# A change to a kernel

A Trainium2 kernel in raw Bass. Each change is traced through the code before it is run; then its result is given, and at the end why.

## The inputs

From the reference program:

~~~python
D_MODEL = 1024
BATCH = 1
SEQ = 512
DEPTH = 2
HEAD_DIM = 64
PLE_DIM = 256
GRID_W = 64
ROPE_THETA = 10000.0
RMS_EPS = 1e-6
D_FF = 2816
A_HEADS = 12
A_KV_HEADS = 4
A_GROUP = A_HEADS // A_KV_HEADS
A_RADIUS = 128
B_PAIRS = ((128, 1), (512, 4), (2048, 16))
B_SLOTS = 4
B_HEADS = B_SLOTS * len(B_PAIRS)
C_HEADS = D_MODEL // HEAD_DIM
NA_KH = 8
NA_KW = 16
A_Q = A_HEADS * HEAD_DIM
A_KV = A_KV_HEADS * HEAD_DIM
B_W = B_HEADS * HEAD_DIM
AB_IN = A_Q + 2 * A_KV + 3 * B_W
AB_OUT = A_Q + B_SLOTS * HEAD_DIM
C_IN = 3 * C_HEADS * HEAD_DIM
C_OUT = C_HEADS * HEAD_DIM
N_EVEN = (DEPTH + 1) // 2
N_ODD = DEPTH // 2
NEG_INF = -1e30
DEPTH_2 = 1
EPS = 1e-6
D_MIX = D_MODEL
HG_HEADS = 4
HG_DK = 128
HG_DV = 128
HG_WIDTH = HG_HEADS * HG_DV
HG_CHUNK = 64
NSA_HEADS = 8
NSA_KV_GROUPS = 2
NSA_HD = 64
NSA_WIDTH = NSA_HEADS * NSA_HD
NSA_KV = NSA_KV_GROUPS * NSA_HD
CMP_BLOCK = 32
CMP_STRIDE = 16
CMP_HIDDEN = 256
SEL_BLOCK = 64
N_SEL = 16
WINDOW = 512
Q_BLOCK = 128
TOP_K = 8
def setup_inputs(seed=0):
    out = dict(first_inputs(seed))
    for name, value in second_inputs(seed + 1).items():
        if name != "x":
            out[name + "_2"] = value
    return out
def setup_inputs(seed=0):
    import zlib
    import numpy as np
    out = dict(_drawn_inputs(seed))
    spreads = {}
    factors = {'sink_a': 56.32,
     'norm1_g_2': 2.969,
     'hg_norm_g_2': 16.467,
     'cmp_pos_k_2': 8.0,
     'cmp_b1_k_2': 60.97,
     'cmp_pos_v_2': 14.085,
     'cmp_b1_v_2': 64.0,
     'final_g_2': 7.93,
     'norm2_g_2': 4.7,
     'router_bias_2': 3.366}
    for name, (base, spread) in spreads.items():
        noise = np.random.default_rng([zlib.crc32(name.encode()), seed]).standard_normal(out[name].shape)
        drawn = base * np.exp(spread * noise) if base else spread * noise
        out[name] = __import__('jax').numpy.asarray(drawn.astype(out[name].dtype))
    for name, factor in factors.items():
        out[name] = (out[name] * factor).astype(out[name].dtype)
    return out
~~~

## The kernel

This version passes the check below. Parts that the changes do not touch are left out, as marked.

~~~python
from contextlib import ExitStack, contextmanager
import numpy as np
import concourse.bass as bass
from concourse import mybir
ALU = mybir.AluOpType
ACT = mybir.ActivationFunctionType
AX = mybir.AxisListType
F32 = mybir.dt.float32
F32R = mybir.dt.float32r
I32 = mybir.dt.int32
P = 128
T = 512
TT = T // P
D = 1024
# ... lines 15 to 17 left out
HD = 64
# ... lines 19 to 22 left out
N_EXP = 64
EXP_H = 256
TOP_K = 8
MAX_BLOCKS = T * TOP_K // P + N_EXP
MIN_BLOCKS = T * TOP_K // P
NS = 3
SCMAX = 384 + 512 + 512
ROUTED_SCALE = 2.5
HG_SCALE = 128 ** -0.5
N_CMP = (T - 32) // 16 + 1
GELU_C = 2.0 * (2.0 / np.pi) ** 0.5
A_PAIRS = [(0, 3), (1, 4), (2, 5), (6, 9), (7, 10), (8, 11)]
N_PAIRS = [(0, 4), (1, 5), (2, 6), (3, 7)]
# ... lines 36 to 69 left out
        self.eng, self.sem, self.n, self.turn = eng, sem, 0, None
# ... lines 71 to 86 left out
def block_kernel(nc, dr, out, stop_at=None):
    with ExitStack() as ctx:
        def sb(name, n):
            return ctx.enter_context(nc.sbuf_tensor(name, [P, n], F32))
        def sem(name):
            return ctx.enter_context(nc.semaphore(name))
        def tiles(ap, n):
            return ap.rearrange("p (a n) -> p a n", n=n)
# ... lines 95 to 97 left out
        xn_buf = sb("xn_buf", KD * T)
# ... lines 99 to 103 left out
        big = sb("big", 16384)
        s_buf = sb("s_buf", NS * SCMAX)
        pt_buf = sb("pt_buf", 2 * SCMAX)
        assert 2 * NF * T <= 16384 + NS * SCMAX + 2 * SCMAX
        mask = sb("mask", 3072)
        rot = sb("rot", 2 * T)
        eye = sb("eye", P)
# ... lines 111 to 113 left out
        sil_buf = sb("sil_buf", 2 * T)
# ... lines 115 to 118 left out
        small = sb("small", 512)
        cols = sb("cols", NCOL)
        mod = sb("mod", 64)
        ps_t = ctx.enter_context(nc.psum_tensor("ps", [P, 8 * T], F32))
        h, xn, mixed = tiles(h_buf[:, :], T), tiles(xn_buf[:, :], T), tiles(mixed_buf[:, :], T)
# ... lines 124 to 128 left out
        ps = tiles(ps_t[:, :], T)
# ... lines 130 to 139 left out
        def col(name):
            a, n = COLS[name]
            return cols[:, a:a + n]
# ... lines 143 to 161 left out
        ada = {n: sem(f"ada_{n}") for n in ("c", "used", "ps", "read")}
# ... lines 163 to 211 left out
        def plan_c():
# ... lines 213 to 215 left out
            for p in range(8):
                for t in range(TT):
                    lo, b = C_LO[t], 2 * (len(units) % 2)
                    slot = len(units) // 2 % 3
                    units.append(dict(
                        mms=[(b + hf, 0, 256, q[64 * hf:64 * hf + 64, p, t * P:t * P + P], kk[64 * hf:64 * hf + 64, p, lo:lo + 256])
# ... lines 222 to 225 left out
                        chunks=[(hf, c * P, v[:, lo // 64 + 2 * c, (2 * p + hf) * HD:(2 * p + hf + 1) * HD])
                                for c in range(2) for hf in range(2)],
                        pair=p, t=t))
            return units
        R_HQ, R_HF, R_HG = 0, 4 * T, 8 * T
        R_NQ, R_NR, R_KCV, R_KSW = 12 * T, 16 * T, 20 * T, 22 * T
        R_VI = 24 * T
        R_VSW = R_VI + TT * T
# ... lines 234 to 239 stand in the diff
        def plan_n():
# ... lines 241 to 261 stand in the diff
        at = pairs = 0
        copies, owner = {"act": 0, "dve": 0}, []
        def piece(eng):
            copies[eng] += 1
            owner.append((eng, copies[eng]))
            return len(owner) - 1, eng, copies[eng]
        for name, units in (("ab", plan_ab()), ("c", plan_c())):
            for j in range(len(units) + 1):
                if j < len(units):
# ... lines 271 to 273 left out
                    un["pieces"] = [(*piece("dve" if (j % 2 == 1 if n == 4 else k == 1) else "act"), 4 * k, min(4 * k + 4, n))
                                    for k in range((n + 3) // 4)]
                if j > 0 and units[j - 1]["last"]:
                    units[j - 1]["spread"] = piece("act")
# ... lines 278 to 287 stand in the diff
        negm_p, den_p, rden_p = ([small[:, a + 8 * j:a + 8 * j + 8] for j in range(2)] for a in (128, 144, 168))
# ... lines 289 to 300 stand in the diff
        cm = {n: sem(f"cm_{n}") for n in ("blk", "g1", "th", "hid", "kv")}
        rt = {n: sem(f"rt_{n}") for n in ("lg", "sig")}
        moe = {n: sem(f"moe_{n}") for n in ("sil", "hid", "dn", "sh")}
# ... lines 304 to 325 left out
        o_out = [sem(f"o_out{s}") for s in range(2)]
        ROWS = 12
# ... lines 328 to 344 left out
        rows = [big[:, r * D:(r + 1) * D] for r in range(ROWS)]
# ... lines 346 to 349 left out
        before, iota_t = mask[:, 0:P], mask[:, P:P + T]
# ... lines 351 to 370 left out
        def each_unit(eng, phase, part, work=None):
# ... lines 372 to 377 left out
            def turn(i, last):
                for j in range(step):
                    if not last or j + 2 < step:
                        part(phase, i, step, j + 2, floats((j + 2) % step))
                    if work is not None:
                        work(i, j)
# ... lines 384 to 392 left out
        def _(sp):
# ... lines 394 to 424 left out
            def stream_down(phase):
                with sp.Fori(0, KD // 2) as i:
                    for j in range(6):
# ... lines 428 to 430 left out
                        sp.dma_start(stage[j % 2][:, 0:n], dr[phase][bass.ds(2 * i + j // 3, 1), :, a:a + n].rearrange(
                            "a p n -> p (a n)")).then_inc(loaded[j % 2], 16)
                        if phase in ADA_PART and j >= 2:
# ... lines 434 to 443 stand in the diff
                    stream(f"gu_{l}_{k}")
                    stream_down(f"down_{l}_{k}")
                elif st.startswith("ple"):
                    l = st[-1]
                    sp.wait_ge(h_ready, NORM_H[f"ple_{l}"])
                    sp.dma_start(p_buf, dr["pT"][int(l), :, :]).then_inc(p_in, 16)
                    stream(f"pg_{l}")
# ... lines 451 to 457 stand in the diff
                    def bias(n):
                        sp.dma_start(mask[:, n % 3 * D:(n % 3 + 1) * D], dr["rpb"][n, :, :]).then_inc(c_bias_in[n % 3], 16)
                    stream("in_c")
                    sp.wait_ge(h_ready, H_AT["mix_0"])
                    sp.wait_ge(ada["ps"], 12)
# ... lines 463 to 472 left out
                    for n in range(3, 16):
                        sp.wait_ge(fo["sc_read"], 2 * (FOLDED["c"]["at"] + 2 * (n - 2)))
                        bias(n)
                    others("out_c")
                elif st == "mix_2":
                    stream("in_2")
# ... lines 479 to 486 stand in the diff
                    sp.wait_ge(h_ready, H_AT["mix_2"])
                    sp.dma_start(mask[:, 0:709], dr["mask_m"]).then_inc(tab["const_in"], 16)
                    others("shared")
                    sp.wait_ge(tab["tok_sb"], TT)
                    sp.dma_start(dr["tok"].rearrange("(t p) n -> p t n", p=P), tok).then_inc(tab["tok_out"], 16)
# ... lines 492 to 549 left out
        def _(pe):
# ... lines 551 to 643 left out
            def folded(name):
# ... lines 645 to 651 left out
                for i in range(len(units) + 3):
# ... lines 653 to 670 left out
                    if i >= 3:
# ... lines 672 to 682 left out
                            last = nc.tensor.matmul(ps[64 * hf:64 * hf + 64, 6 + un["pair"] % 2, un["t"] * P:un["t"] * P + P], v,
                                                    pt_part[j % 2][:, c * P:c * P + P], start=(c < 2), stop=(c >= nk - 2))
                        last.then_inc(fo["pv"], 1)
                        if un["last"]:
                            k = un["spread"][0]
                            pe.wait_ge(fo["rden"], n + 1)
                            bank_free(k)
                            for t in range(TT):
                                for hf in range(2):
                                    rd = rden_p[un["pair"] % 2][:, 4 * hf + t:4 * hf + t + 1].to_broadcast([P, HD])
                                    last = nc.tensor.matmul(ps[64 * hf:64 * hf + 64, 4 + k % 2, t * P:t * P + P], rd, eye[:, :],
# ... lines 694 to 733 stand in the diff
                def values(i):
                    hd, lv = i // 8, i % 8
                    pe.wait_ge(hg["mul"], i + 1)
                    if lv == 0 and hd >= 2:
                        pe.wait_ge(hg["o_out"], hd - 1)
# ... lines 739 to 775 left out
            def compress():
# ... lines 777 to 791 left out
                for kv in range(2):
                    pe.wait_ge(cm["hid"], kv + 1)
                    w2 = tiles(col("w2k" if kv == 0 else "w2v"), HD)
                    hb = s_buf[:, 2048 + kv * 128:2048 + kv * 128 + 124].rearrange("p (j n) -> p j n", j=2)
# ... lines 796 to 805 stand in the diff
                    for k in range(KD):
                        if t == 0:
# ... lines 808 to 895 left out
                pe.sem_inc(bk["dn"], 1)
# ... lines 897 to 930 left out
            for st in STAGES:
# ... lines 932 to 965 left out
                elif st == "mix_2":
                    norm_sum("first")
                    norm_sum("norm1")
                    dense("in_2", "norm1")
# ... lines 970 to 976 stand in the diff
                    router()
# ... lines 978 to 988 left out
        def _(act):
# ... lines 990 to 1022 left out
            def operand(k, *ready, shift=None):
                act.wait_ge(*ready)
                if shift is None:
                    ins = nc.scalar.activation(x_hi[:, k, :], mixed[:, k, :], ACT.Copy)
                else:
                    ins = nc.scalar.activation(x_hi[:, k, :], mixed[:, k, :], ACT.Identity, bias=shift[:, k:k + 1])
                ins.then_inc(x_hi_ready, 1)
            def ffn(st):
# ... lines 1031 to 1033 left out
                def work(i, j):
# ... lines 1035 to 1038 left out
                    else:
                        act.wait_ge(evac_done, i * 2 + (U + 4))
                        nc.scalar.activation(hid_buf[:, bass.ds(i * T, T)], tmp[:, 0, :], ACT.Copy).then_inc(hid_hi_ready, 1)
                weights(f"gu_{l}_{k}", work)
                if st == "ffn1_0":
                    nc.scalar.activation(mod[:, 56:64], col("c"), ACT.Silu).then_inc(ada["c"], 1)
                weights(f"down_{l}_{k}")
            def folded(name):
# ... lines 1047 to 1052 stand in the diff
                        negm, den = negm_p[un["pair"] % 2], den_p[un["pair"] % 2]
                        for hf in range(2):
                            k = 4 * hf + un["t"]
                            act.wait_ge(fo["sc_read"], 2 * (at + i) + hf + 1)
                            if hf == 0 and un["first"] and n >= 2:
                                act.wait_ge(fo["rden"], n - 1)
                            width = sum(m[2] for m in un["masks"][hf])
                            p = s_part[i % 3][:, 768 * hf:768 * hf + width]
                            nc.scalar.activation(p, p, ACT.Exp, scale=-1.0, bias=negm[:, k:k + 1], accum_out=den[:, k:k + 1]
                                                 ).then_inc(fo["exps"], 1)
                        if un["last"] and un["sinks"] is not None:
                            if un["pair"] > 0:
                                act.wait_ge(fo["rden"], n)
                            for hf in range(2):
                                sink = un["sinks"][hf]
# ... lines 1068 to 1122 stand in the diff
                nc.scalar.activation(z, z, ACT.Sigmoid).then_inc(hg["sig"], 1)
                nc.scalar.activation(big[:, R_HG:R_NQ], big[:, R_HG:R_NQ], ACT.Silu).then_inc(hg["sig"], 1)
                gt = big[:, R_GATE:R_GATE + TT * 24]
# ... lines 1126 to 1159 left out
            for st in STAGES:
# ... lines 1161 to 1191 left out
                elif st == "mix_2":
# ... lines 1193 to 1199 left out
                    nc.scalar.activation(small[:, 64:72], small[:, 64:72], ACT.Exp).then_inc(hg["lbe"], 1)
                    hgrn_gates()
                    for kv in range(2):
                        act.wait_ge(cm["th"], kv + 1)
# ... lines 1204 to 1212 stand in the diff
                elif st == "moe":
                    def h_tokens(t):
                        act.wait_ge(tab["xt_ps"], t + 1)
                        b = 2 + 2 * (t % 2)
                        nc.scalar.activation(x_tok[:, t, :], ps_t[:, b * T:b * T + D], ACT.Copy).then_inc(tab["xt_sb"], 1)
# ... lines 1218 to 1276 left out
                    def evacuate(s, i):
                        act.wait_ge(bk["dn"], i * 2 + (s + 2))
                        act.wait_ge(o_out[s], i * 16 + 16)
                        b = 4 + 2 * s
                        nc.scalar.activation(o_sb[s], ps_t[:, b * T:b * T + D], ACT.Copy).then_inc(bk["oev"], 1)
# ... lines 1282 to 1379 left out
        def _(dve):
# ... lines 1381 to 1402 left out
            def operand(name, shift=None):
                for k in range(KD):
                    dve.wait_ge(x_hi_ready, PART_AT[name] + k + 1)
                    hi = x_hi[:, k, :].bitcast(F32)
                    if shift is None:
                        ins = nc.vector.tensor_tensor(x_lo[:, k, :], mixed[:, k, :], hi, ALU.subtract)
                    else:
                        ins = nc.vector.scalar_tensor_tensor(out=x_lo[:, k, :], in0=mixed[:, k, :], scalar=shift[:, k:k + 1],
                                                             in1=hi, op0=ALU.add, op1=ALU.subtract)
                    ins.then_inc(x_ready, 1)
# ... lines 1413 to 1495 left out
            def folded(name):
# ... lines 1497 to 1500 left out
                    link(nc.vector.tensor_scalar(nsink, col("sink"), -1.0, None, ALU.mult))
                for i in range(len(units) + 5):
# ... lines 1503 to 1545 left out
                    if i >= 5 and units[i - 5]["last"]:
# ... lines 1547 to 1551 left out
                            m = by_column(m)
                        elif un["pair"] >= 6:
# ... lines 1554 to 1615 stand in the diff
                    blk = s_buf[:, kv * 1024:kv * 1024 + 992].rearrange("p (l g c) -> p g c l", l=16, g=2)
                    src = big[:, R_KCV + kv * T:R_KCV + (kv + 1) * T]
                    for g in range(2):
                        for par in range(2):
                            for half in range(2):
                                r = slice(64 * g, 64 * g + 64)
                                tk = src[r, 16 * half:16 * half + 16 * N_CMP].rearrange("p (c m q) -> p c m q", m=8, q=2)
# ... lines 1623 to 1627 left out
            def compress():
# ... lines 1629 to 1641 left out
                for kv in range(2):
                    x1 = s_buf[:, 2048 + kv * 128:2048 + kv * 128 + 124]
                    t3 = s_buf[:, 2304 + kv * 128:2304 + kv * 128 + 124]
# ... lines 1645 to 1654 stand in the diff
                lg = col("lb")
                m = small[:, 72:76]
                link(nc.vector.tensor_tensor(m, lg[:, 0:4], lg[:, 4:8], ALU.max))
                nc.vector.tensor_tensor(lbs[:, 0:4], lg[:, 0:4], m, ALU.subtract)
                nc.vector.tensor_tensor(lbs[:, 4:8], lg[:, 4:8], m, ALU.subtract).then_inc(hg["lbe"], 1)
# ... lines 1660 to 1902 left out
                        nc.vector.tensor_tensor(y, y, rows[n % ROWS], ALU.add).then_inc(fin["row"], 1)
                        dve.wait_ge(fin["row"], n + 1)
                    link(nc.vector.tensor_tensor(y, y, g2_row, ALU.mult))
                    nc.vector.tensor_tensor(y, y, x_tok[:, t, :], ALU.add).then_inc(fin["sum"], 1)
# ... lines 1907 to 1913 left out
            for st in STAGES:
# ... lines 1915 to 1944 left out
                    dve.sem_inc(FOLDED["ab"]["qkv"], 1)
# ... lines 1946 to 1959 left out
                elif st == "mix_2":
# ... lines 1961 to 1973 left out
                    for k in range(4):
                        dve.wait_ge(units_done, U + k + 1)
                        src = ps[:, k % 2, :]
# ... lines 1977 to 1984 left out
                    compress_blocks()
                    hgrn_gates()
# ... lines 1987 to 1996 stand in the diff
                    norm("norm2", xn)
# ... lines 1998 to 2005 left out
def _halves(w):
    n, _, cols = (u := _units(w, 256)).shape
# ... lines 2008 to 2013 left out
    q, kk = np.arange(P)[:, None], np.arange(896)[None, :]
# ... lines 2015 to 2018 left out
    step = 4 * (ki - qi)
    mask_ab = np.concatenate(
        [where(np.abs(near) <= 128)] + [where(np.abs(step + d) <= 64) for d in range(-3, 4)]
        + [where(np.abs(step) <= 256), where((np.abs(step) <= 1024) & (step % 16 == 0))], axis=1)
# ... lines 2023 to 2032 left out
    mask_n = np.concatenate([causal, where(cmp_ok).reshape(P, TT * 32)], axis=1)
    mask_n = np.concatenate([mask_n, (np.arange(P) >= 31).astype(np.float32)[:, None]], axis=1)
# ... lines 2035 to 2037 left out
        half = 64 >> lv
# ... lines 2039 to 2049 left out
    return dict(mask_ab=mask_ab, mask_c=mask_c, mask_n=mask_n, mask_h=mask_h, mask_m=mask_m, rot=rot,
                eye=np.eye(P, dtype=np.float32))
# ... lines 2052 to 2077 left out
    bias = []
# ... lines 2079 to 2084 left out
    hq, hf, hi, hgt, nq, kc, vc, ks, vs, kw, vw, ng = np.split(
        f("w_in_2")[0], np.cumsum([512] * 5 + [128] * 6).tolist(), axis=1)
# ... lines 2087 to 2094 left out
    gu, dn = f("w_exp_gu_2")[0], f("w_exp_dn_2")[0]
# ... lines 2096 to 2113 left out
def _program(nc, arrays, stop_at=None):
    dr = {n: nc.dram_tensor(f"in_{n}", a.shape, F32, kind="ExternalInput").ap() for n, a in arrays.items()}
    dr["tok"] = nc.dram_tensor("tokens", [T, D], F32, kind="Internal").ap()
    dr["slots"] = nc.dram_tensor("slot_rows", [MAX_BLOCKS, P, D], I32, kind="Internal").ap()
    dr["block_e"] = nc.dram_tensor("block_experts", [1, P], I32, kind="Internal").ap()
# ... lines 2119 to 2128 left out
~~~

## The check

Each version is built for the chip and then run in the instruction-level simulator with its race detector on. The run must end, and the outputs must be finite and agree with the reference within bounds. A version can fail by a data race, a semaphore race, a deadlock, NaN or inf, wrong values, a read of memory that it has not written, or a refusal by the build. The simulator fills memory that was never written with NaN and refuses most reads of bytes that still belong to an earlier tile.

## Change 1, to the kernel above

~~~diff
--- before.py
+++ after.py
@@ -234,6 +234,7 @@
         R_GATE = R_VSW + TT * 256
         R_KCMP = R_GATE + TT * 24
         R_VCMP = R_KCMP + 32
+        N_MASK = 1024
         gates = tiles(big[:, R_GATE:R_GATE + TT * 24], 24)
         kcmp = big[:, R_KCMP:R_KCMP + 32]
         vcmp = tiles(big[:, R_VCMP:R_VCMP + 2 * HD], HD)
@@ -241,21 +242,17 @@
             q, qr = tiles(big[:, R_NQ:R_NR], T), tiles(big[:, R_NR:R_KCV], T)
             kk = tiles(big[:, R_KSW:R_VI], T)
             v = tiles(big[:, R_VSW:R_GATE], 256)
+            rows = [slice(64 * hf, 64 * hf + 64) for hf in range(2)]
             units = []
             for p in range(4):
-                for hf in range(2):
-                    r = slice(64 * hf, 64 * hf + 64)
-                    for t in range(TT):
-                        n = (t + 1) * P
-                        segs = [(qr[r, p, t * P:t * P + P], kk[r, 0, 0:n], mask[:, 384 - t * P:512], 0, n),
-                                (qr[r, p, t * P:t * P + P], kk[r, 1, 0:n], mask[:, 384 - t * P:512], n, n),
-                                (q[r, p, t * P:t * P + P], kcmp[r, :], mask[:, 512 + 32 * t:544 + 32 * t], 2 * n, 32)]
-                        chunks = [(g, g * n + c * P, P, v[:, c, g * P + hf * HD:g * P + hf * HD + HD])
-                                  for g in range(2) for c in range(t + 1)]
-                        chunks.append((2, 2 * n, 32, vcmp[0:32, hf, :]))
-                        units.append(dict(segs=segs, groups=[(0, n), (n, n), (2 * n, 32)], sink=None, chunks=chunks,
-                                          gate=3 * N_PAIRS[p][hf], pair=p, out=4 + p, half=hf, t=t,
-                                          last=hf == 1 and t == TT - 1, first=hf == 0 and t == 0))
+                for t in range(TT):
+                    n, tk = (t + 1) * P, slice(t * P, t * P + P)
+                    units.append(dict(
+                        mms=[(2 * g + hf, n, qr[rows[hf], p, tk], kk[rows[hf], g, 0:n]) for g in range(2) for hf in range(2)],
+                        mask=mask[:, N_MASK + 384 - t * P:N_MASK + 512], n=n, pair=p, t=t, first=t == 0, last=t == TT - 1,
+                        chunks=[(hf, T * (2 * g + hf) + c * P, v[:, c, g * P + hf * HD:g * P + hf * HD + HD])
+                                for c in range(t + 1) for g in range(2) for hf in range(2)],
+                        cmp=[(hf, q[rows[hf], p, tk], kcmp[rows[hf], :], (p * TT + t) * 32) for hf in range(2)]))
             return units
         FOLDED = {}
         fo = {n: sem(f"fo_{n}") for n in ("sc_ready", "sc_read", "exps", "pt_ready", "pts_act", "pts_dve", "pv", "out", "es", "rden")}
@@ -278,10 +275,23 @@
             FOLDED[name] = dict(units=units, at=at, pairs=pairs, mask_in=sem(f"{name}_mask_in"), qkv=sem(f"{name}_qkv"))
             at += len(units)
             pairs += units[-1]["pair"] + 1
-        att = {n: sem(f"att_{n}") for n in ("sc_ready", "sc_read", "negm", "exps", "probs", "pt_ready", "pts", "pv", "out")}
-        ATT = {"n": dict(att, units=plan_n(), at=0, pairs=0, mask_in=sem("n_mask_in"), qkv=sem("n_qkv"), sc=(0,), pt=(3,))}
+        att = {n: sem(f"att_{n}") for n in ("mask_in", "qkv", "sc_ready", "sc_read", "exps", "probs", "pt_ready", "pts", "pv", "out",
+                                            "c_ready", "c_less", "c_exp", "c_probs")}
+        n_units, C_AT, turns_n = plan_n(), 3, 0
+        for j, un in enumerate(n_units):
+            un["pieces"] = list(range(turns_n, turns_n + un["t"] + 1))
+            turns_n += un["t"] + 1
+            if j == C_AT:
+                c_pieces = [turns_n, turns_n + 1]
+                turns_n += 2
         es_ready = sem("es_ready")
         spread_at = [un["spread"][0] for f in FOLDED.values() for un in f["units"] if un["last"]]
+        n_s = [xn_buf[:, 0:2048], xn_buf[:, 2048:4096], s_buf[:, 0:2048]]
+        n_pt = [pt_buf[:, 0:2048], s_buf[:, 2048:4096]]
+        n_neg, n_den = ([small[:, a + 4 * j:a + 4 * j + 4] for j in range(2)] for a in (0, 8))
+        n_rden, n_fac = small[:, 16:20], small[:, 24:28]
+        c_p, c_pt = mask[:, 1792:2816], sil_buf[:, :]
+        c_max, c_den, c_fac = small[:, 328:360], small[:, 360:392], small[:, 392:424]
         s_part = [xn_buf[:, 0:1536], xn_buf[:, 1536:3072], s_buf[:, 0:1536]]
         pt_part = [pt_buf[:, 0:1536], s_buf[:, 1536:3072]]
         v_shifted = sem("v_shifted")
@@ -289,12 +299,6 @@
         es_p, nsink = small[:, 160:168], small[:, 184:196]
         r_sb = acc[:, :]
         c_bias_in = [sem(f"c_bias_in{s}") for s in range(3)]
-        mx = small[:, 0:8]
-        negm = small[:, 8:16]
-        den = small[:, 16:24]
-        es = small[:, 24:26]
-        fac = small[:, 32:40]
-        rden = small[:, 40:48]
         p_in, p_upper, p_parted = sem("p_in"), sem("p_upper"), sem("p_parted")
         hg = {n: sem(f"hg_{n}") for n in ("mask_in", "sig", "ln_in", "ln", "diff", "e", "ql", "kl", "qk", "mul", "pv",
                                           "ex", "kx", "x_ps", "x_sb", "o_sq", "o_sum", "o_std", "o_out", "lbe")}
@@ -434,10 +438,6 @@
                             if j == 2:
                                 sp.wait_ge(units_done, BASE[phase][0])
                             load_ada(ADA_PART[phase], i, j - 2)
-            def att_mask(name, ap, n, after=None):
-                if after is not None:
-                    sp.wait_ge(*after)
-                sp.dma_start(mask[:, 0:n], dr[ap]).then_inc((ATT if name == "n" else FOLDED)[name]["mask_in"], 16)
             for st in STAGES:
                 if st.startswith("ffn"):
                     l, k = st[-1], int(st[3]) - 1
@@ -451,7 +451,8 @@
                     stream(f"pp_{l}")
                 elif st == "mix_0":
                     stream("in_ab")
-                    att_mask("ab", "mask_ab", 1536, (ada["ps"], 4))
+                    sp.wait_ge(ada["ps"], 4)
+                    sp.dma_start(mask[:, 0:1536], dr["mask_ab"]).then_inc(FOLDED["ab"]["mask_in"], 16)
                     stream("v_ab")
                     stream("out_ab")
                 elif st == "mix_1":
@@ -479,8 +480,8 @@
                     stream("tok_2")
                     sp.wait_ge(h_ready, H_AT["mix_1"])
                     sp.dma_start(mask[:, 0:1024], dr["mask_h"]).then_inc(hg["mask_in"], 16)
+                    sp.dma_start(mask[:, N_MASK:N_MASK + 641], dr["mask_n"]).then_inc(att["mask_in"], 16)
                     stream("cmp")
-                    att_mask("n", "mask_n", 641, (hg["o_out"], 4))
                     stream("out_2")
                 elif st == "moe":
                     first_two("shared")
@@ -694,40 +695,59 @@
                                                             start=True, stop=True)
                             last.then_inc(fo["pt_ready"], 1)
                 pe.wait_ge(evacuated["act"], units[-1]["spread"][2])
-            def attention(name):
-                a = ATT[name]
-                units, ns, np_ = a["units"], len(a["sc"]), len(a["pt"])
-                pe.wait_ge(a["qkv"], 1)
+            def gated():
+                units = n_units
+                pe.wait_ge(att["qkv"], 1)
+                def turn(k, srcs):
+                    if k >= 2:
+                        pe.wait_ge(att["pts"], k - 1)
+                    for c, src in enumerate(srcs):
+                        last = nc.tensor.transpose(ps[:, 4 + k % 2, c * P:c * P + P], src, eye[:, :])
+                    last.then_inc(att["pt_ready"], 1)
                 for i in range(len(units) + 3):
                     if i < len(units):
-                        if i >= ns:
-                            pe.wait_ge(a["sc_read"], a["at"] + i - ns + 1)
-                        for g, (q, kk, _, _, n) in enumerate(units[i]["segs"]):
-                            last = nc.tensor.matmul(ps[:, a["sc"][i % ns] + g, 0:n], q, kk, start=True, stop=True)
-                        last.then_inc(a["sc_ready"], 1)
+                        if i > 0:
+                            pe.wait_ge(att["sc_read"], 4 * i)
+                        for b, n, q, kk in units[i]["mms"]:
+                            last = nc.tensor.matmul(ps[:, b, 0:n], q, kk, start=True, stop=True)
+                        last.then_inc(att["sc_ready"], 1)
+                    if i == 0:
+                        for un in units:
+                            for hf, q, kk, c in un["cmp"]:
+                                last = nc.tensor.matmul(ps[:, 6 + hf, c:c + 32], q, kk, start=True, stop=True)
+                        last.then_inc(att["c_ready"], 1)
                     if 2 <= i <= len(units) + 1:
                         j = i - 2
                         un = units[j]
-                        pe.wait_ge(a["probs"], j + 1)
-                        if j >= np_:
-                            pe.wait_ge(a["pts"], a["at"] + j - np_ + 1)
-                        for c, (g, c0, n, _) in enumerate(un["chunks"]):
-                            b = a["pt"][j % np_] + c // 4
-                            last = nc.tensor.transpose(ps[0:n, b, (c % 4) * P:(c % 4) * P + P],
-                                                       s_buf[:, (j % NS) * SCMAX + c0:(j % NS) * SCMAX + c0 + n], eye[:, :])
-                        last.then_inc(a["pt_ready"], 1)
+                        pe.wait_ge(att["probs"], j + 1)
+                        for m, k in enumerate(un["pieces"]):
+                            turn(k, [n_s[j % 3][:, a:a + P] for _, a, _ in un["chunks"][4 * m:4 * m + 4]])
+                        if j == C_AT:
+                            pe.wait_ge(att["c_probs"], 1)
+                            for hf in range(2):
+                                turn(c_pieces[hf], [c_p[:, T * hf + p * P:T * hf + p * P + P] for p in range(4)])
                     if i >= 3:
                         j = i - 3
                         un = units[j]
-                        pe.wait_ge(a["pts"], a["at"] + j + 1)
+                        pe.wait_ge(att["pts"], un["pieces"][-1] + 1)
                         if un["first"] and un["pair"] >= 2:
-                            pe.wait_ge(a["out"], a["pairs"] + un["pair"] - 1)
-                        o = ps[64 * un["half"]:64 * un["half"] + 64, 6 + un["pair"] % 2, un["t"] * P:un["t"] * P + P]
-                        for c, (_, _, n, v) in enumerate(un["chunks"]):
-                            b0 = (j % 2) * SCMAX + c * P
-                            last = nc.tensor.matmul(o, v, pt_buf[0:n, b0:b0 + P],
-                                                    start=(c == 0), stop=(c == len(un["chunks"]) - 1))
-                        last.then_inc(a["pv"], 1)
+                            pe.wait_ge(att["out"], un["pair"] - 1)
+                        elif un["first"]:
+                            pe.wait_ge(att["c_less"], 1)
+                        if un["last"] and un["pair"] == 0:
+                            pe.wait_ge(att["pts"], c_pieces[-1] + 1)
+                        b = 6 + un["pair"] % 2
+                        for c, (hf, _, v) in enumerate(un["chunks"]):
+                            last = nc.tensor.matmul(ps[64 * hf:64 * hf + 64, b, un["t"] * P:un["t"] * P + P], v,
+                                                    n_pt[j % 2][:, c * P:c * P + P], start=(un["first"] and c < 2), stop=False)
+                        if un["last"]:
+                            for t in range(TT):
+                                r = slice(32 * t, 32 * t + 32)
+                                for hf in range(2):
+                                    a = T * hf + un["pair"] * P
+                                    last = nc.tensor.matmul(ps[64 * hf:64 * hf + 64, b, t * P:t * P + P], vcmp[r, hf, :],
+                                                            c_pt[r, a:a + P], start=False, stop=(t == TT - 1))
+                        last.then_inc(att["pv"], 1)
             def hgrn():
                 q, kk = tiles(big[:, R_HQ:R_HF], T), tiles(big[:, R_HF:R_HG], T)
                 v = tiles(big[:, R_VI:R_VSW], T)
@@ -796,10 +816,12 @@
                     for g in range(2):
                         for j in range(2):
                             if kv == 0:
-                                o, a, b = ps[64 * g:64 * g + 64, 4, 0:N_CMP], w2[:, j, :], hb[:, j, g * 31:g * 31 + 31]
-                            else:
-                                o, a, b = ps[0:N_CMP, 5, g * HD:g * HD + HD], hb[:, j, g * 31:g * 31 + 31], w2[:, j, :]
-                            last = nc.tensor.matmul(o, a, b, start=(j == 0), stop=(j == 1))
+                                last = nc.tensor.matmul(ps[64 * g:64 * g + 64, 4, 0:N_CMP], w2[:, j, :], hb[:, j, g * 31:g * 31 + 31],
+                                                        start=(j == 0), stop=(j == 1))
+                                continue
+                            for r in range(0, P, 32):
+                                last = nc.tensor.matmul(ps[r:r + N_CMP, 5, g * HD:g * HD + HD], hb[:, j, g * 31:g * 31 + 31], w2[:, j, :],
+                                                        start=(j == 0), stop=(j == 1))
                     last.then_inc(cm["kv"], 1)
             def router():
                 for t in range(TT):
@@ -970,7 +992,7 @@
                     token_major("tok_2")
                     compress()
                     hgrn()
-                    attention("n")
+                    gated()
                     dense("out_2", "out_2")
                 elif st == "moe":
                     token_major_h()
@@ -1047,6 +1069,22 @@
                 a = FOLDED[name]
                 units, at = a["units"], a["at"]
                 for i in range(len(units) + 4):
+                    if i >= 4 and units[i - 4]["last"]:
+                        n = a["pairs"] + units[i - 4]["pair"]
+                        k = units[i - 4]["spread"][0]
+                        act.wait_ge(fo["pt_ready"], k + 1)
+                        if n > 0:
+                            act.wait_ge(fo["out"], n)
+                        nc.scalar.activation(r_sb, ps[:, 4 + k % 2, :], ACT.Copy).then_inc(fo["pts_act"], 1)
+                    if 2 <= i <= len(units) + 1:
+                        j = i - 2
+                        for k, eng, _, c0, c1 in units[j]["pieces"]:
+                            if eng == "act":
+                                act.wait_ge(fo["pt_ready"], k + 1)
+                                if j >= 2:
+                                    act.wait_ge(fo["pv"], at + j - 1)
+                                nc.scalar.activation(pt_part[j % 2][:, c0 * P:c1 * P], ps[:, 4 + k % 2, 0:(c1 - c0) * P], ACT.Copy
+                                                     ).then_inc(fo["pts_act"], 1)
                     if i < len(units):
                         un = units[i]
                         n = a["pairs"] + un["pair"]
@@ -1068,55 +1106,35 @@
                                 last = nc.scalar.activation(es_p[:, 4 * hf:4 * hf + 4], negm[:, 4 * hf:4 * hf + 4], ACT.Exp,
                                                             bias=col("sink")[:, sink:sink + 1])
                             last.then_inc(es_ready, 1)
-                    if i >= 4 and units[i - 4]["last"]:
-                        n = a["pairs"] + units[i - 4]["pair"]
-                        k = units[i - 4]["spread"][0]
-                        act.wait_ge(fo["pt_ready"], k + 1)
-                        if n > 0:
-                            act.wait_ge(fo["out"], n)
-                        nc.scalar.activation(r_sb, ps[:, 4 + k % 2, :], ACT.Copy).then_inc(fo["pts_act"], 1)
-                    if 2 <= i <= len(units) + 1:
-                        j = i - 2
-                        for k, eng, _, c0, c1 in units[j]["pieces"]:
-                            if eng == "act":
-                                act.wait_ge(fo["pt_ready"], k + 1)
-                                if j >= 2:
-                                    act.wait_ge(fo["pv"], at + j - 1)
-                                nc.scalar.activation(pt_part[j % 2][:, c0 * P:c1 * P], ps[:, 4 + k % 2, 0:(c1 - c0) * P], ACT.Copy
-                                                     ).then_inc(fo["pts_act"], 1)
-            def attention(name):
-                a = ATT[name]
-                units, np_ = a["units"], len(a["pt"])
+            def gated():
+                units = n_units
+                def evacuate(k, o):
+                    act.wait_ge(att["pt_ready"], k + 1)
+                    nc.scalar.activation(o, ps[:, 4 + k % 2, :], ACT.Copy).then_inc(att["pts"], 1)
                 for i in range(len(units) + 2):
-                    if i < len(units):
-                        un, b = units[i], i % 2
-                        act.wait_ge(a["negm"], i + 1)
-                        if i >= 2:
-                            act.wait_ge(a["probs"], i - 1)
-                        if un["sink"] is not None:
-                            nc.scalar.activation(es[:, b:b + 1], negm[:, 4 * b:4 * b + 1], ACT.Exp,
-                                                 bias=col("sink")[:, un["sink"]:un["sink"] + 1])
-                        for g, (c0, n) in enumerate(un["groups"]):
-                            p = s_buf[:, (i % NS) * SCMAX + c0:(i % NS) * SCMAX + c0 + n]
-                            last = nc.scalar.activation(p, p, ACT.Exp, bias=negm[:, 4 * b + g:4 * b + g + 1],
-                                                        accum_out=den[:, 4 * b + g:4 * b + g + 1])
-                        last.then_inc(a["exps"], 1)
                     if i >= 2:
                         j = i - 2
-                        un, b = units[j], j % 2
-                        act.wait_ge(a["pt_ready"], a["at"] + j + 1)
                         if j >= 2:
-                            act.wait_ge(a["pv"], a["at"] + j - 1)
-                        full = sum(c[2] == P for c in un["chunks"])
-                        bank = a["pt"][j % np_]
-                        src = ps_t[:, bank * T:bank * T + full * P]
-                        last = nc.scalar.activation(pt_buf[:, b * SCMAX:b * SCMAX + full * P], src, ACT.Copy)
-                        if full < len(un["chunks"]):
-                            n = un["chunks"][-1][2]
-                            last = nc.scalar.activation(
-                                pt_buf[0:n, b * SCMAX + full * P:b * SCMAX + full * P + P],
-                                ps_t[0:n, bank * T + full * P:bank * T + full * P + P], ACT.Copy)
-                        last.then_inc(a["pts"], 1)
+                            act.wait_ge(att["pv"], j - 1)
+                        for m, k in enumerate(units[j]["pieces"]):
+                            evacuate(k, n_pt[j % 2][:, m * T:m * T + T])
+                        if j == C_AT:
+                            for hf in range(2):
+                                evacuate(c_pieces[hf], c_pt[:, T * hf:T * hf + T])
+                    if i < len(units):
+                        n = units[i]["n"]
+                        if i >= 2:
+                            act.wait_ge(att["probs"], i - 1)
+                        for g in range(2):
+                            for hf in range(2):
+                                k = 2 * g + hf
+                                act.wait_ge(att["sc_read"], 4 * i + k + 1)
+                                p = n_s[i % 3][:, T * k:T * k + n]
+                                nc.scalar.activation(p, p, ACT.Exp, scale=-1.0, bias=n_neg[i % 2][:, k:k + 1],
+                                                     accum_out=n_den[i % 2][:, k:k + 1]).then_inc(att["exps"], 1)
+                    if i == 1:
+                        act.wait_ge(att["c_less"], 2)
+                        nc.scalar.activation(c_p, c_p, ACT.Exp).then_inc(att["c_exp"], 1)
             def hgrn_gates():
                 z = big[:, R_HF:R_HG]
                 act.wait_ge(evac_done, u("in_2") + 2 + 12)
@@ -1204,9 +1222,9 @@
                         t3 = s_buf[:, 2304 + kv * 128:2304 + kv * 128 + 124]
                         nc.scalar.activation(t3, t3, ACT.Sigmoid, scale=GELU_C).then_inc(cm["g1"], 1)
                     hgrn()
-                    attention("n")
+                    gated()
                     for k in range(KD):
-                        operand(k, *((hg["o_out"], k + 1) if k < 4 else (att["out"], ATT["n"]["pairs"] + k - 3)))
+                        operand(k, *((hg["o_out"], k + 1) if k < 4 else (att["out"], k - 3)))
                     for j in range(2):
                         upper("out_2", 0, 2, j)
                     weights("out_2")
@@ -1554,62 +1572,61 @@
                             o, rd = (x.rearrange("p (t i) -> p t i", t=4) for x in (o, rd))
                             m = by_class(m)
                         nc.vector.tensor_tensor(m, o, rd, ALU.mult).then_inc(fo["out"], 1)
-            def attention(name):
-                a = ATT[name]
-                units, ns = a["units"], len(a["sc"])
-                dve.wait_ge(a["mask_in"], 16)
-                done = 0
+            def gated():
+                units = n_units
+                c32 = lambda ap: ap.rearrange("p (n c) -> p n c", c=32)
+                def compressed(step):
+                    if step == 0:
+                        dve.wait_ge(att["c_ready"], 1)
+                        ok = mask[:, None, N_MASK + 512:N_MASK + 640].to_broadcast([P, 4, P])
+                        for hf in range(2):
+                            ins = nc.vector.tensor_tensor(tiles(c_p[:, T * hf:T * hf + T], P), tiles(ps[:, 6 + hf, :], P), ok, ALU.add)
+                        ins.then_inc(att["c_less"], 1)
+                        dve.wait_ge(att["c_less"], 1)
+                        link(nc.vector.tensor_reduce(c_max, c32(c_p), AX.X, ALU.max))
+                        nc.vector.tensor_tensor(c32(c_p), c32(c_p), c_max[:, :, None].to_broadcast([P, 32, 32]), ALU.subtract
+                                                ).then_inc(att["c_less"], 1)
+                    elif step == 2:
+                        dve.wait_ge(att["c_exp"], 1)
+                        link(nc.vector.tensor_reduce(c_den, c32(c_p), AX.X, ALU.add))
+                        link(nc.vector.reciprocal(c_fac, c_den))
+                        f = c_fac.rearrange("p (h k t) -> p h k t", h=2, k=4)
+                        gt = gates.rearrange("p t (h k g) -> p h k t g", h=2, k=4)
+                        for hf in range(2):
+                            ins = nc.vector.tensor_tensor(f[:, hf], f[:, hf], gt[:, hf, :, :, 0], ALU.mult)
+                        link(ins)
+                    elif step == 3:
+                        nc.vector.tensor_tensor(c32(c_p), c32(c_p), c_fac[:, :, None].to_broadcast([P, 32, 32]), ALU.mult
+                                                ).then_inc(att["c_probs"], 1)
                 for i in range(len(units) + 4):
                     if i < len(units):
-                        un, b = units[i], i % 2
-                        dve.wait_ge(a["sc_ready"], a["at"] + i + 1)
-                        if i >= NS:
-                            dve.wait_ge(a["pt_ready"], a["at"] + i - NS + 1)
-                        if i >= 2:
-                            dve.wait_ge(a["exps"], a["at"] + i - 1)
-                        for g, (_, _, add, c0, n) in enumerate(un["segs"]):
-                            last = nc.vector.tensor_tensor_reduce(
-                                out=s_buf[:, (i % NS) * SCMAX + c0:(i % NS) * SCMAX + c0 + n], in0=ps[:, a["sc"][i % ns] + g, 0:n],
-                                in1=add, scale=1.0, scalar=-3e38, op0=ALU.add, op1=ALU.max,
-                                accum_out=mx[:, 4 * b + g:4 * b + g + 1])
-                        last.then_inc(a["sc_read"], 1)
-                        dve.wait_ge(a["sc_read"], a["at"] + i + 1)
-                        ng = len(un["segs"])
-                        m = mx[:, 4 * b:4 * b + ng]
-                        if un["sink"] is not None:
-                            ins = nc.vector.tensor_scalar(negm[:, 4 * b:4 * b + 1], m,
-                                                          col("sink")[:, un["sink"]:un["sink"] + 1], -1.0, ALU.max, ALU.mult)
-                        elif len(un["groups"]) < ng:
-                            ins = nc.vector.tensor_reduce(negm[:, 4 * b:4 * b + 1], m, AX.X, ALU.max, negate=True)
-                        else:
-                            ins = nc.vector.tensor_scalar(negm[:, 4 * b:4 * b + ng], m, -1.0, None, ALU.mult)
-                        ins.then_inc(a["negm"], 1)
+                        un = units[i]
+                        dve.wait_ge(att["sc_ready"], i + 1)
+                        if i >= 3:
+                            dve.wait_ge(att["pt_ready"], units[i - 3]["pieces"][-1] + 1)
+                        for g in range(2):
+                            for hf in range(2):
+                                k, n = 2 * g + hf, un["n"]
+                                nc.vector.tensor_tensor_reduce(
+                                    out=n_s[i % 3][:, T * k:T * k + n], in0=ps[:, k, 0:n], in1=un["mask"], scale=-1.0, scalar=3e38,
+                                    op0=ALU.add, op1=ALU.min, accum_out=n_neg[i % 2][:, k:k + 1]).then_inc(att["sc_read"], 1)
+                    compressed(i)
                     if 1 <= i <= len(units):
                         j = i - 1
-                        un, b = units[j], j % 2
-                        ng = len(un["groups"])
-                        dve.wait_ge(a["exps"], a["at"] + j + 1)
-                        dn = den[:, 4 * b:4 * b + ng]
-                        if un["sink"] is not None:
-                            link(nc.vector.tensor_tensor(rden[:, 4 * b:4 * b + 1], dn, es[:, b:b + 1], ALU.add))
-                            dn = rden[:, 4 * b:4 * b + 1]
-                        if "gate" in un:
-                            link(nc.vector.reciprocal(rden[:, 4 * b:4 * b + ng], dn))
-                            gt = gates[:, un["t"], un["gate"]:un["gate"] + 3]
-                            nc.vector.tensor_tensor(fac[:, 4 * b:4 * b + 2], rden[:, 4 * b:4 * b + 2], gt[:, 1:3], ALU.mult)
-                            ins = nc.vector.tensor_tensor(fac[:, 4 * b + 2:4 * b + 3], rden[:, 4 * b + 2:4 * b + 3], gt[:, 0:1],
-                                                          ALU.mult)
-                        else:
-                            ins = nc.vector.reciprocal(fac[:, 4 * b:4 * b + ng], dn)
-                        link(ins)
-                        for g, (c0, n) in enumerate(un["groups"]):
-                            p = s_buf[:, (j % NS) * SCMAX + c0:(j % NS) * SCMAX + c0 + n]
-                            ins = nc.vector.tensor_scalar(p, p, fac[:, 4 * b + g:4 * b + g + 1], None, ALU.mult)
-                        ins.then_inc(a["probs"], 1)
+                        un = units[j]
+                        dve.wait_ge(att["exps"], 4 * j + 4)
+                        link(nc.vector.reciprocal(n_rden, n_den[j % 2]))
+                        gt = gates[:, un["t"], :].rearrange("p (h c) -> p h c", h=2)[:, :, 3 * un["pair"] + 1:3 * un["pair"] + 3]
+                        link(nc.vector.tensor_tensor(n_fac.rearrange("p (g h) -> p h g", h=2), n_rden.rearrange("p (g h) -> p h g", h=2),
+                                                     gt, ALU.mult))
+                        for k in range(4):
+                            p = n_s[j % 3][:, T * k:T * k + un["n"]]
+                            ins = nc.vector.tensor_scalar(p, p, n_fac[:, k:k + 1], None, ALU.mult)
+                        ins.then_inc(att["probs"], 1)
                     if i >= 4 and units[i - 4]["last"]:
                         un = units[i - 4]
-                        dve.wait_ge(a["pv"], a["at"] + i - 3)
-                        nc.vector.tensor_copy(mixed[:, un["out"], :], ps[:, 6 + un["pair"] % 2, :]).then_inc(a["out"], 1)
+                        dve.wait_ge(att["pv"], i - 3)
+                        nc.vector.tensor_copy(mixed[:, 4 + un["pair"], :], ps[:, 6 + un["pair"] % 2, :]).then_inc(att["out"], 1)
             def compress_blocks():
                 for kv in range(2):
                     pe_c = col("pe_k" if kv == 0 else "pe_v")
@@ -1645,10 +1662,12 @@
                     dve.wait_ge(cm["g1"], kv + 1)
                     nc.vector.tensor_tensor(x1, x1, t3, ALU.mult).then_inc(cm["hid"], 1)
                 nc.vector.memset(kcmp, 0.0)
-                link(nc.vector.memset(big[0:32, R_VCMP:R_VCMP + 2 * HD], 0.0))
+                link(nc.vector.memset(big[:, R_VCMP:R_VCMP + 2 * HD], 0.0))
                 dve.wait_ge(cm["kv"], 2)
                 nc.vector.tensor_copy(kcmp[:, 0:N_CMP], ps[:, 4, 0:N_CMP])
-                link(nc.vector.tensor_copy(big[0:N_CMP, R_VCMP:R_VCMP + 2 * HD], ps[0:N_CMP, 5, 0:2 * HD]))
+                for r in range(0, P, 32):
+                    ins = nc.vector.tensor_copy(big[r:r + N_CMP, R_VCMP:R_VCMP + 2 * HD], ps[r:r + N_CMP, 5, 0:2 * HD])
+                link(ins)
             def hgrn_gates():
                 f = tiles(big[:, R_HF:R_HG], T)
                 lbs = small[:, 64:72]
@@ -1987,10 +2006,10 @@
                     compress()
                     hgrn()
                     g3 = gates[:, 0, :].rearrange("p (n c) -> p n c", c=3)
-                    dve.wait_ge(ATT["n"]["mask_in"], 16)
-                    link(nc.vector.tensor_scalar(g3[:, :, 0], g3[:, :, 0], mask[:, 640:641], None, ALU.mult))
-                    dve.sem_inc(ATT["n"]["qkv"], 1)
-                    attention("n")
+                    dve.wait_ge(att["mask_in"], 16)
+                    link(nc.vector.tensor_scalar(g3[:, :, 0], g3[:, :, 0], mask[:, N_MASK + 640:N_MASK + 641], None, ALU.mult))
+                    dve.sem_inc(att["qkv"], 1)
+                    gated()
                     operand("out_2")
                     residual("out_2", st, mod[:, 16:24])
                 elif st == "moe":
~~~

### Trace

1. Hunks in order.
- Plan: `N_MASK = 1024`; `plan_n` now makes 16 units (4 pairs × 4 tiles), both head halves together.
- Semaphores: `att` gains `c_ready`, `c_less`, `c_exp`, `c_probs`; pieces are numbered.
- Buffers: `n_s`, `n_pt`, `c_p` (mask 1792:2816), `c_pt` (`sil_buf`), and `small` 0:28 and 328:424.
- SP: `att_mask` goes; `mask_n` lands at mask 1024:1665 beside `mask_h`.
- PE: `gated()`; `compress` repeats the value product at partitions 0, 32, 64, 96.
- ACT: in `folded`, evacuation moves ahead of the exponentials; `gated()`.
- DVE: `gated()`, `compressed(step)`, vcmp copies, mask offset.

2. Do the spaces fit? `mask` has 3072 columns; 0:1024, 1024:1665 and 1792:2816 are disjoint. `xn_buf` is 4096, `s_buf` 3*1408 = 4224 against 4096 used, `pt_buf` 2816 against 2048, `sil_buf` 1024 against 1024. R_VCMP = 15360+96+32 = 15488, ending at 15616 of 16384. All fit. Other users of `small[:, 328:424]` would be in left-out lines.

3. The wait on `hg["o_out"]` was lost with `att_mask`. Does the mask DMA now overwrite live data? It guarded 0:641, which `mask_h` held. The new target starts at 1024, so `mask_h` survives. The earlier bias tables are protected by `sp.wait_ge(h_ready, H_AT["mix_1"])` in front of both DMAs. DVE waits 16 on `att["mask_in"]` before using the table, and only this DMA increments it.

4. Layout. For tile t the mask slice is 1408-128t to 1536, width 128(t+1) = n. Scores go to bank 2g+hf and to `n_s` at 512(2g+hf). A chunk at `T * (2 * g + hf) + c * P` reads the same block. Tile 0 has 4 chunks (one full bank), tile 3 has 16 (2048 columns); every evacuation of 512 columns reads written bytes.

5. Signs. The reduce stores -(s+mask) and its minimum, -max; `scale=-1.0` plus that bias gives exp(s-max). Masked entries vanish. Factor k=2g+hf is written through `p (g h) -> p h g` from gate column 12hf+3pair+1+g, the same gates as before.

6. Compressed branch. Scores for (p,t) sit at 32(4p+t) in bank 6+hf. Mask columns 1536:1664 broadcast over four pairs match t*32+c. Transposing block p puts row 32t+c against the query, so `c_pt[32t:32t+32, 512hf+128p]` meets the vcmp copy at partition 32t. Columns of `c_fac` are ordered (hf,p,t), the order of `f`. Rows with no legal block keep finite denominators, and their gate is zeroed through column 1664.

7. Are all four vcmp copies written? PE writes `ps[r:r + N_CMP, 5, ...]` for r=0,32,64,96, each j=0 starting and j=1 stopping in its own quadrant. DVE first zeros all 128 partitions, links, waits `cm["kv"]` 2, then copies 31 rows at each r. Row 31 stays zero, and column 31 of kcmp likewise. The final link precedes the `qkv` increment.

8. Piece numbers: unit 0 has 0, unit 1 has 1-2, unit 2 has 3-5, unit 3 has 6-9, `c_pieces` are 10-11, unit 4 starts at 12. PE and ACT emit them in this order. PE piece 12 waits pts 11, meaning piece 10 has left bank 4.

9. First trips. PE i=0 writes scores and the compressed scores. DVE reads four banks (sc_read 4), adds the mask to banks 6 and 7, c_less 1, subtracts, c_less 2. PE i=1 needs 4. ACT i=0 gives exps 4; ACT i=1 gives exps 8, then c_exp 1. DVE i=1 gives probs 1; PE i=2 transposes unit 0; ACT i=2 evacuates it. DVE i=2 takes c_exp 1 and DVE i=3 gives c_probs 1. PE needs that only at i=5.

10. Middle trip. At i=5 PE transposes unit 3; piece 6 needs pts 5, produced by ACT i=4, which needs pv 1 from PE i=3. Piece 8 needs pts 7; ACT i=5 needs only pv 2, given at PE i=4. At i=6 PE needs pts 10 and then 12 for unit 3; ACT reaches 12 within its i=5. DVE i=7 copies pair 0 at pv 4. Pair 2 enters bank 6 at PE i=11 after out 1. The last copy is at DVE i=19 on pv 16, given at PE i=18. No circular wait.

11. Reuse. `n_s` is rewritten after unit i-3's last transpose; `n_pt[j%2]` after pv j-1; `n_neg` after the exps that DVE awaited in its previous trip; `n_den` after probs i-1. Bank 6 and bank 7 are first overwritten by PV under c_less 1, attached to the second addition, behind which the first also lies on the in-order DVE queue.

12. Written bits. `start` is true only for c<2 of tile 0: hf=0 clears quadrants 0-1, hf=1 clears 2-3. Columns of tiles 1-3 are then clear, so their first product overwrites and the rest add. The compressed product adds last with start=False. The Trainium skill's PSUM page gives exactly this disjoint-column idiom.

13. Can PE row tiles collide? Scores use rows 64hf in separate banks. The new `vcmp[r, hf, :]` products use row tiles 0,32,64,96, all into bank b, with no wait between t and t+1. The skill's PSUM page warns that different row tiles writing one bank × quadrant can raise a collision on hardware. The same page has MATMULs start and complete in program order. The suspicion remains for real silicon; whether the simulator's detector looks between two PE writes is not shown.

14. Folded ACT reorder. At trip i the evacuation of unit i-2 needs its exps (trip i-2) and pv of unit i-4 (PE trip i-1). The spread of i-4 comes before pieces of i-2, as numbered. The spread needs `rden`; the DVE lines computing it are left out, but the exps and es of unit i-4 were issued four trips earlier. Nothing printed makes it depend on exps i.

15. Operand legality: starts are 0/32/64/96, both matmul operands share them, ACT and DVE read PSUM as fp32, and the reduce has one PSUM input. Values, counters and lifetimes agree. The riskiest access is the four-row-tile accumulation into bank 6 or 7; program-order completion on PE and the attached `pv` increment close it for its DVE reader. The forecast is a pass, with the row-tile bank conflict as the main reserve.

Verdict before the run: it passes the check (chance of passing: 71 in 100).

### Result

The version failed with a data race.

~~~text
PsumBankConflict: PSUM bank conflict (core 0): PE WRITE(ps) and the earlier PE WRITE(ps) both use PSUM bank 6, partitions 0-31, and nothing orders them: the earlier instruction is PE instruction #11303 and engine PE is only synchronized with PE instructions through #11266. PSUM collision: two Tensor Engine matmuls from different row tiles (stationary operands at SBUF partitions 0 and 32, tiling mode 32x64) write the same PSUM bank quadrant (partitions 0-63 and 0-63) without ordering. The PE array runs different row tiles of one tiling mode concurrently; on trn2 this is NRT error 1004 (PSUM_COLLISION) at 4 or more fp32 columns per matmul and silently wrong sums at 1-2 columns.
Prior Instruction I-6968 :  PE Matmult out=[dt.float32@ps_set+3072:[[4096, 64], [1, 128]]] in=[dt.float32@sil_buf_set:[[1024, 32], [1, 128]], dt.float32@big_set+15488:[[16384, 32], [1, 64]]] start_tensor_calc=False stop_tensor_calc=False tile_size=(32, 64) tile_position=(0, 0) 
Current Instruction I-6970 :  PE Matmult out=[dt.float32@ps_set+3200:[[4096, 64], [1, 128]]] in=[dt.float32@sil_buf_set+32768:[[1024, 32], [1, 128]], dt.float32@big_set+539776:[[16384, 32], [1, 64]]] start_tensor_calc=False stop_tensor_calc=False tile_size=(32, 64) tile_position=(32, 0) 
~~~

## Trying a fix

Step 13 found this: PE writes I-6968 and I-6970 are the `vcmp` products for t=0 and t=1, row tiles 0 and 32, both in bank 6, partitions 0-63. A repair can supply completion waits between successive t; `c_ready` can carry them without another semaphore.

~~~diff
--- before.py
+++ after.py
@@ -744,8 +744,12 @@
                             for t in range(TT):
                                 r = slice(32 * t, 32 * t + 32)
+                                if t > 0:
+                                    pe.wait_ge(att["c_ready"], 1 + (TT - 1) * un["pair"] + t)
                                 for hf in range(2):
                                     a = T * hf + un["pair"] * P
                                     last = nc.tensor.matmul(ps[64 * hf:64 * hf + 64, b, t * P:t * P + P], vcmp[r, hf, :],
                                                             c_pt[r, a:a + P], start=False, stop=(t == TT - 1))
+                                if t < TT - 1:
+                                    last.then_inc(att["c_ready"], 1)
                         last.then_inc(att["pv"], 1)
             def hgrn():
~~~

Each row tile now starts after the previous one's second product has completed. `c_ready` stands at 1 after the scores and gains three per pair, so the waits are 2 to 4, then 5 to 7, up to 13. The last product still increments `pv`. DVE's wait for 1 precedes the added increments through `c_less`. The main reserve is a fault in later pairs or the output projection that the conflict hid. Chance of passing: 83 in 100.

The patched version passed the check.

The run confirms that waiting for both products of one t before the next removes the conflict, and that the reused `c_ready` counts neither race nor deadlock; the patched version was not run on a chip. It cures the fault and keeps the change whole. It gives up the overlap of the row tiles at each pair's end. No other printed place needs the same mending.

## Why change 1 failed

The deciding rule, in the message and in the Trainium skill's PSUM page, is that different row tiles of one tiling mode must not write one bank × quadrant unordered. That page measured error 1004 at 4 or more columns; here there are 128, so a chip would be harmed too. Before the change the compressed product used only `vcmp[0:32, hf, :]`, so its short contraction always sat in row tile 0.

The trace in hindsight. Step 13 reached the exact place: "row tiles 0,32,64,96, all into bank b, with no wait between t and t+1". It then set against the hazard that MATMULs start and complete in program order, and left the detector's behaviour open. Step 15 closes the access only for its DVE reader, which holds, but it keeps the conflict between the products as a mere reserve and forecasts a pass; that forecast is what was wrong. Ordered starts and ends do not keep two products from overlapping: the skill's TensorE page has matmuls on different row groups start about 4 ns apart and run concurrently, and its PSUM page reports the collision for two TensorE writes as measured.

The `pv` increment on the last product protects the later DVE read, not product against product. The patched version keeps that increment and adds a wait for completion between the products of successive t.

The neighbouring cases in the same code show the contrast. Scores from rows `64 * hf` go to separate banks `2 * g + hf`, and the compressed scores to `6 + hf`; the four value products in `compress` contract all partitions.

To carry over. Where a change slices a matmul's contraction to fewer than 128 partitions at several start partitions, check that different row tiles of one tiling mode do not write one PSUM bank × quadrant without a wait or an explicit drain between them; disjoint columns and program order on PE do not make it safe.
